# A change to a kernel

A Trainium2 kernel in raw Bass. Each change is traced through the code before it is run; then its result is given, and at the end why.

## The inputs

From the reference program:

~~~python
D_MODEL = 1024
BATCH = 1
SEQ = 512
DEPTH = 2
N_A = DEPTH // 2
N_B = DEPTH - N_A
N_VRES = max(N_A - 1, 0)
HEAD_DIM = 64
N_HEADS = D_MODEL // HEAD_DIM
D_FF = 4 * D_MODEL
DECAY_LORA = 64
AAA_LORA = 64
MV_LORA = 32
GATE_LORA = 160
Q_BLOCK = 128
N_MOD = 6
NORM_EPS = 1e-6
GN_EPS = 64e-5
L2_EPS = 1e-12
CTX_LEN = 256
GRID_W = 64
N_MIXERS = 2
EXPAND = 2
D_INNER = EXPAND * D_MODEL
MLSTM_HEADS = 4
MLSTM_HEAD_DIM = D_INNER // MLSTM_HEADS
CHUNK = 64
CONV_K = 3
FOURIER_GROUPS = 8
FOURIER_GROUP_DIM = D_INNER // FOURIER_GROUPS
N_MLSTM_LAYERS = (DEPTH + 1) // 2
N_FOURIER_LAYERS = DEPTH // 2
LAST_MLSTM = ((DEPTH - 1) // N_MIXERS) * N_MIXERS
EPS = 1e-6
H = MLSTM_HEADS
DH = MLSTM_HEAD_DIM
_drawn_inputs = setup_inputs
def setup_inputs(seed=0):
    out = dict(first_inputs(seed))
    for name, value in second_inputs(seed + 1).items():
        if name != "x":
            out[name + "_2"] = value
    return out
def setup_inputs(seed=0):
    import zlib
    import numpy as np
    out = dict(_drawn_inputs(seed))
    spreads = {}
    factors = {'rw_w1': 8.0,
     'rw_w2': 8.0,
     'rw_kk': 3.925,
     'rw_ka': 3.745,
     'rw_lnw': 4.175,
     'rw_lnb': 6.234,
     'kv_norm_g': 8.0,
     'kv_mod_b': 8.0,
     'kv_kg': 8.0,
     'fx_qg': 8.0,
     'm_conv_b_2': 2.97,
     'm_b_i_2': 8.0}
    for name, (base, spread) in spreads.items():
        noise = np.random.default_rng([zlib.crc32(name.encode()), seed]).standard_normal(out[name].shape)
        drawn = base * np.exp(spread * noise) if base else spread * noise
        out[name] = __import__('jax').numpy.asarray(drawn.astype(out[name].dtype))
    for name, factor in factors.items():
        out[name] = (out[name] * factor).astype(out[name].dtype)
    return out
~~~

## The kernel

This version passes the check below. Parts that the changes do not touch are left out, as marked.

~~~python
from contextlib import ExitStack
import numpy as np
import concourse.bass as bass
from concourse import mybir
F32 = mybir.dt.float32
F32R = mybir.dt.float32r
ACT = mybir.ActivationFunctionType
ALU = mybir.AluOpType
AX = mybir.AxisListType
ds = bass.ds
P = 128
T = 512
D = 1024
KT = D // P
TX = 256
TA = TX + T
NF = 4 * D // P
E2 = 2048
ET = E2 // P
CH = 64
NC = T // CH
BLK = 2048
# ... lines 23 to 27 left out
HALF = 0.6065306597126334
# ... lines 29 to 32 left out
def blocks(w, width=256, kt=8):
    w = np.asarray(w)
    rows, n = w.shape
    b = w.reshape(rows // (P * kt), kt, P, n // width, width).transpose(3, 0, 2, 1, 4)
    b = b.reshape(-1, P, kt * width)
    out = np.zeros((b.shape[0], P, BLK), w.dtype)
    out[:, :, :kt * width] = b
    return out
def padded(w, rows, n):
    out = np.zeros((rows, n), np.asarray(w).dtype)
    out[:w.shape[0], :w.shape[1]] = w
    return out
def stream(x):
    def mlp(i):
        up, down = x["mlp_up"][i], x["mlp_down"][i]
# ... lines 48 to 64 stand in the diff
    seq += [("split", f"mlp0_{j}", b) for j, b in enumerate(mlp(0))]
    kv = x["kv_w"]
    wqg = x["fx_wqg"][0]
    seq += [("split", "kvk", blocks(kv[:, :D])),
            ("split", "kvf", blocks(padded(kv[:, 2 * D:], D, P), P)),
            ("split", "kvv", blocks(kv[:, D:2 * D])),
            ("split", "fq", blocks(wqg)),
            ("split", "fo", blocks(x["fx_wo"][0]))]
    seq += [("split", f"mlp1_{j}", b) for j, b in enumerate(mlp(1))]
    w_in = x["m_w_in_2"][0]
    wif = np.asarray(x["m_w_if_2"][0])
    seq.append(("split", "xm0", blocks(w_in[:, :512])))
    for h in range(4):
        c, after = slice(512 * h, 512 * (h + 1)), slice(512 * (h + 1), 512 * (h + 2))
        gate = np.zeros((1, P, 12, P), wif.dtype)
        for t in range(3):
            for d in range(2):
                part = wif[d, t, c].reshape(4, P, 8).transpose(1, 0, 2)
                gate[0, :, 4 * t:4 * t + 4, 64 * d:64 * d + 4] = part[:, :, :4]
                gate[0, :, 4 * t:4 * t + 4, 64 * d + 32:64 * d + 36] = part[:, :, 4:]
        g = np.zeros((1, P, BLK), wif.dtype)
        g[:, :, :12 * P] = gate.reshape(1, P, -1)
        if h < 3:
            seq.append(("split", f"xm{h + 1}", blocks(w_in[:, after])))
        seq += [("split", f"q{h}", blocks(x["m_w_q_2"][0, h], 512, 4)),
                ("split", f"k{h}", blocks(x["m_w_k_2"][0, h], 512, 4)),
                ("raw", f"gate{h}", g)]
    f_in = x["f_w_in_2"][0]
    seq += [("split", "o", blocks(w_in[:, E2:2 * E2])),
            ("split", "z", blocks(w_in[:, 2 * E2:])),
            ("split", "mo", blocks(x["m_w_out_2"][0])),
            ("split", "fu", blocks(f_in[:, :E2])),
            ("split", "fz", blocks(np.asarray(f_in)[:, E2 + folded_channels()])),
            ("split", "fo2", blocks(np.asarray(x["f_w_out_2"][0])[folded_channels()]))]
    return seq
def turned_blocks(w):
    w = np.asarray(w)
    return w.T.reshape(-1, 2, P, D).transpose(0, 2, 1, 3).reshape(-1, P, 2 * D)
def vectors(x):
# ... lines 104 to 112 left out
    v["w0"], v["a0"] = cols(x["rw_w0"][0]), cols(x["rw_a0"][0])
# ... lines 114 to 129 left out
def constants():
# ... lines 131 to 140 left out
    c["keep"] = np.tile(np.arange(T) % CH != 0, (P, 1))
# ... lines 142 to 182 left out
        at = 0
# ... lines 184 to 187 left out
class Dry:
# ... lines 189 to 191 left out
    tensor_copy = tensor_reduce = reciprocal = memset = dma_start = then_inc = wait_ge = nop = _same
    tensor_tensor_scan = affine_select = _same
class Engine:
# ... lines 195 to 209 left out
    def last(self):
        return self.latest, self.book.base.get(self.latest, 0) + self.made[self.latest]
# ... lines 212 to 225 left out
        def at(start, step, i):
            return {s: start.get(s, 0) + (i * step[s] if step[s] else 0) for s in step}
# ... lines 228 to 235 left out
    def inc(self):
        self.made += 1
        return self.handle, 1
# ... lines 239 to 241 left out
    def at(self, n):
        return self.handle, self.base + n
# ... lines 244 to 273 left out
def program(nc, A, out, plan, vat, cat):
    ctx = ExitStack()
    with ctx:
        book = Book(nc, ctx)
        PE, AC, VE, GP, SP = book.engines
        sem = book.sem
        signal = book.flag
# ... lines 281 to 301 left out
        def tiles(name, at, n=None, dt=F32, shape=None):
            shape = shape or [P, n, T]
            words = int(np.prod(shape[1:]))
            assert at * T + words <= NT * T, (name, at, words, NT)
            if name not in named:
                named[name] = nc.alloc_sbuf_tensor_at(name, shape, dt, offset=off0 + at * 2048)
            return named[name]
        ps = ctx.enter_context(nc.psum_tensor("ps", [P, 8, 512], F32))
        def V(name, i=None, n=1):
            at, width = vat[name]
            return vec[:, at:at + width] if i is None else vec[:, at + i:at + i + n]
        def C(name):
            at, width = cat[name]
            return con[:, at:at + width]
        ident, ones, head = C("ident"), C("ones"), C("head")
        raws = [kind for kind, _, n in plan for _ in range(n)]
        seqno, firsts, n_split, n_raw = [], {}, 0, 0
# ... lines 319 to 361 left out
        def split_weights(pool, upto):
            upto = min(upto, n_split)
            while sent["pool"] < upto:
# ... lines 365 to 371 left out
                def one(k, i):
# ... lines 373 to 376 left out
                    pool.tensor_tensor(whi[:, s], wraw[:, f], C("zero").broadcast_to([P, BLK]), ALU.add).then_inc(sem("w_high"), 1)
# ... lines 378 to 397 left out
        acc_ready = sem("acc_ready")
        acc_free = [sem(f"acc_free{b}") for b in range(NACC)]
        turn = {"acc": 0, "banks": NACC}
        def block_of(e, q, i, xhi, xlo, nk, width, tokens=((0, T),), k0=0, first=True, final=True, m0=0, mn=None,
                     open_bank=None, tell=True, bank_free=None, tile_ready=None):
            s = q % SPL
            wh = whi[:, s, :nk * width].rearrange("p (k c) -> p k c", k=nk)
            wl = wlo[:, s, :nk * width].rearrange("p (k c) -> p k c", k=nk)
            e.wait_ge(w_split, q + i + 1)
            told = not tell
            for m in range(width // P if mn is None else mn):
                for a, (t0, nt) in enumerate(tokens):
                    if open_bank is None or first:
                        b = turn["acc"] % turn["banks"]
                        turn["acc"] += 1
                        for w in (bank_free() if bank_free else PE.again(acc_free[b])):
                            e.wait_ge(*w)
                        if open_bank is not None:
                            open_bank[m] = b
                    else:
                        b = open_bank[m]
                    mc = slice((m0 + m) * P, (m0 + m + 1) * P)
                    for k in range(nk):
                        if tile_ready and m == 0 and a == 0:
                            e.wait_ge(*tile_ready(k))
                        passes = ((wh, xhi), (wh, xlo), (wl, xhi))
                        for j, (w, x) in enumerate(passes):
                            o = e.matmul(ps[:, b, :nt], w[:, k, mc], x[:, k0 + k, t0:t0 + nt],
                                         start=first and k == 0 and j == 0,
                                         stop=final and k == nk - 1 and j == 2)
                            if not told:
                                o.then_inc(w_used, 1)
                                told = True
                    if final:
                        o.then_inc(*PE.up(acc_ready))
        def block_by_tile(e, q, xhi, xlo, tile_ready, tokens=((0, T),), bank_free=None):
# ... lines 434 to 497 left out
        def root(e, rooted, at=7):
            e.activation(stat[:, 0], ps[:, at, :4], ACT.Sqrt, bias=C("epsn"), scale=1.0 / D).then_inc(*rooted.inc())
        def inverse_root(e, rooted, inverted):
            e.wait_ge(*rooted.at(1))
            e.reciprocal(stat[:, 1], stat[:, 0]).then_inc(*inverted.inc())
        def spread_root(e, inverted, spread):
# ... lines 504 to 507 left out
            o.then_inc(*spread.inc())
        def norm_of_x(gain, shift, fresh=True):
            rooted, inverted, spread = signal("rooted"), signal("inverted"), signal("root_spread")
# ... lines 511 to 520 left out
            def on_dve(e):
                if fresh:
                    inverse_root(e, rooted, inverted)
                    e.wait_ge(*spread.at(1))
# ... lines 525 to 535 left out
        def gains(e, j, g, scale):
            e.scalar_tensor_tensor(coef[:, j], scale, 1.0, g, ALU.add, ALU.mult).then_inc(*VE.up(sem("dve")))
# ... lines 538 to 540 left out
        with nc.Block() as block:
            squared, summed = signal("x_squared"), signal("square_summed")
            rooted, inverted, spread = signal("rooted"), signal("inverted"), signal("root_spread")
# ... lines 544 to 559 left out
            def _(pool):
                for k, name in enumerate(LAGGED):
# ... lines 562 to 576 left out
            def _(pe):
# ... lines 578 to 580 left out
                spread_root(pe, inverted, spread)
            @block.vector
            def _(dve):
# ... lines 584 to 592 left out
                dve.wait_ge(*VE.last())
                dve.wait_ge(*VE.need(sem("vec_loaded"), 16))
                dve.tensor_tensor(mod[0][:, :16], mod[0][:, :16], V("modb0", 0, 16), ALU.add).then_inc(*VE.up(chain))
        small_sb = tiles("small_sb", 73, shape=[P, T])
        stay, one_ka = small_sb[:, :6 * KT], small_sb[:, 192:192 + KT]
        kk_inv = small_sb[:, 64:192].rearrange("p (a g) -> p a g", g=64)
# ... lines 599 to 612 stand in the diff
            turn["banks"] = 3
            scaled, shifted = signal("x_scaled"), signal("x_shifted")
            own_part, mixed = signal("own_part_made"), signal("mixed")
            mix_high, mix_ready = signal("mix_high"), signal("mix_ready")
            hid_high, hid_ready = signal("hid_high"), signal("hid_ready")
            kk_squared, kk_summed = signal("kk_squared"), signal("kk_summed")
# ... lines 619 to 625 stand in the diff
                return V("pair", 5 * k)
            def read_done(n):
                s = acc_free[n % 3]
                return s, book.base.get(s, 0) + n // 3 + 1
            @block.sync
            def _(sp):
                load_weights(sp, ahead(*rwkv_inputs)[0] - 1)
            @block.gpsimd
            def _(pool):
                split_weights(pool, ahead(*rwkv_inputs)[1] - 1)
            @block.tensor
            def _(pe):
                def full(name, n, width, j, after=lambda i: None):
                    buf, first = mix_to[j], KT * MIX_ORDER.index(j)
                    for i in range(n):
                        if i == 0 and width == 256:
                            block_by_tile(pe, firsts[name][1], buf[0], buf[1], lambda k: [mix_ready.at(first + k + 1)])
                        else:
                            block_of(pe, firsts[name][1] + i, 0, buf[0], buf[1], KT, width,
# ... lines 645 to 650 stand in the diff
                            o = pe.matmul(ps[:, 7, 16 * t + 2 * k:16 * t + 2 * k + 2], ksq[:, k % 2, P * t:P * t + P],
# ... lines 652 to 658 stand in the diff
                            o = pe.matmul(ps[64 * h:64 * h + 64, 3, P * t:P * t + P],
# ... lines 660 to 677 stand in the diff
                    dve.scalar_tensor_tensor(x_sb[:, k], x_sb[:, k], coef[:, 0, k:k + 1], ps[:, 7], ALU.mult,
                                             ALU.mult).then_inc(*scaled.inc())
                def mixing(n):
                    j, k = mixes[n]
                    dve.wait_ge(*own_part.at(n + 1))
                    if n >= 2:
                        dve.wait_ge(*mix_ready.at(n - 1))
                    dve.scalar_tensor_tensor(ps[:, 5 + n % 2], hpad[:, k, :T], V(f"mu{j}", k), ps[:, 3 + n % 2],
                                             ALU.mult, ALU.add).then_inc(*mixed.inc())
                def mix_low(n):
                    j, k = mixes[n]
                    dve.wait_ge(*mix_high.at(n + 1))
                    dve.tensor_tensor(mix_to[j][1][:, k], ps[:, 5 + n % 2], mix_to[j][0][:, k].bitcast(F32),
                                      ALU.subtract).then_inc(*mix_ready.inc())
                def mixing_all(j, done):
                    if done:
                        dve.wait_ge(*VE.need(acc_ready, done))
                    first = KT * MIX_ORDER.index(j)
                    for n in range(first, first + KT):
                        mixing(n)
                        if n > first:
                            mix_low(n - 1)
                    mix_low(first + KT - 1)
                def hidden_low(n, x, lo, hi):
                    dve.wait_ge(*hid_high.at(n + 1))
                    dve.tensor_tensor(lo, x, hi.bitcast(F32), ALU.subtract).then_inc(*hid_ready.inc())
                def stepped(o):
# ... lines 705 to 714 stand in the diff
                    def chunked(z):
                        return z.rearrange("p (c t) -> p c t", t=CH)
                    dve.wait_ge(*kk_spread.at(g + 1))
                    if g:
                        dve.wait_ge(*decayed.at(2 * g))
                    else:
                        dve.wait_ge(*small.at(4))
                    dve.scalar_tensor_tensor(ps[:, 5], kx, kkw(g), ps[:, 3], ALU.mult, ALU.mult).then_inc(*decayed.inc())
                    dve.wait_ge(*gain_made.at(g + 1))
                    dve.tensor_tensor(ps[:, 6], ps[:, 4], kx, ALU.mult).then_inc(*keys_made.inc())
                    dve.wait_ge(*decays.at(2 * (g + 1)))
                    dve.wait_ge(*decayed.at(2 * g + 1))
                    n = stepped(dve.scalar_tensor_tensor(chunked(w_sb[:, g]), chunked(ps[:, 5]), -1.0, before, ALU.mult,
# ... lines 728 to 735 stand in the diff
                    dve.wait_ge(*step.at(m))
                    dve.tensor_tensor(ax, ps[:, 5], en[:, g % 2], ALU.mult).then_inc(*decayed.inc())
                gains(dve, 0, V("nmix0"), mod[0][:, 8:16])
                mu0 = vat["mu0"][0]
                dve.tensor_scalar(stay, vec[:, mu0:mu0 + 6 * KT], -1.0, 1.0, ALU.mult, ALU.add).then_inc(*small.inc())
                dve.tensor_scalar(one_ka, V("pair")[:, 1::5], -1.0, 1.0, ALU.mult, ALU.add).then_inc(*small.inc())
                dve.wait_ge(*VE.last())
                for k in range(3):
                    scale(k)
                for n in range(KT):
                    mixing(n)
                    if n + 3 < KT:
                        scale(n + 3)
# ... lines 749 to 752 left out
                mixing_all(4, 0)
                mixing_all(5, KT)
                for n in range(2):
                    rr = slice(64 * n, 64 * n + 64)
                    hidden_low(n, hid[rr, 0], hidl[rr, 0], hidh[rr, 0])
# ... lines 758 to 776 stand in the diff
                def shift(k):
                    act.wait_ge(*scaled.at(k + 1))
                    act.activation(hpad[:, k, 1:], x_sb[:, k], ACT.Identity, bias=mod[0][:, k:k + 1]).then_inc(*shifted.inc())
                def keep():
                    j, k = mixes[parts_made[0]]
                    if parts_made[0] < KT:
                        act.wait_ge(*shifted.at(k + 1))
                    act.activation(ps[:, 3 + parts_made[0] % 2], hpad[:, k, 1:], ACT.Copy,
                                   scale=stay[:, KT * j + k:KT * j + k + 1]).then_inc(*own_part.inc())
                    parts_made[0] += 1
                def round_mix():
                    n = highs[0]
                    act.wait_ge(*mixed.at(n + 1))
                    act.activation(mix_to[mixes[n][0]][0][:, mixes[n][1]], ps[:, 5 + n % 2], ACT.Copy).then_inc(*mix_high.inc())
                    highs[0] += 1
                def high(n):
                    for _ in range(n):
                        if parts_made[0] < len(mixes):
                            keep()
                        round_mix()
                def read_out(dst, func, bias=0.0, rows=slice(0, P)):
                    b = bank()
                    act.wait_ge(*AC.need(acc_ready))
                    act.activation(dst, ps[rows, b], func, bias=bias).then_inc(*AC.up(acc_free[b]))
                def hidden(x, func, hi, rows=slice(0, P)):
                    read_out(x, func, rows=rows)
                    act.wait_ge(*AC.last())
                    act.activation(hi, x, ACT.Copy).then_inc(*hid_high.inc())
                def hidden_half(n, func):
                    rr = slice(64 * n, 64 * n + 64)
                    hidden(hid[rr, 0], func, hidh[rr, 0], rr)
                def decays_of(g):
                    if g:
                        act.wait_ge(*keys_made.at(g))
                    act.activation(ps[:, 4], a_sb[:, g], ACT.Identity, bias=one_ka[:, g:g + 1],
                                   scale=V("pair", 5 * g + 1)).then_inc(*gain_made.inc())
# ... lines 813 to 824 stand in the diff
                    if k:
                        keep()
                    if k >= 2:
                        round_mix()
                high(2)
                for k in range(KT):
                    high(2)
                    read_out(r_sb[:, k], ACT.Copy)
                high(4)
                hidden_half(0, ACT.Tanh)
                high(4)
                hidden_half(1, ACT.Copy)
                high(KT)
                act.wait_ge(*hid_ready.at(2))
# ... lines 839 to 844 stand in the diff
                    act.wait_ge(*AC.last())
# ... lines 846 to 862 stand in the diff
        tt = annex[:, 8:10].rearrange("p a (s t) -> p (a s) t", t=32)
        tn = annex[:, 10:12].rearrange("p a (s t) -> p (a s) t", t=32)
        tmp = annex[:, 12]
        t11 = [annex[:, 13:15].rearrange("p a t -> p (a t)"), arena[:, 69:71].rearrange("p a t -> p (a t)")]
        d_blk, d_inv, d_turn = (nc.dram_tensor(n, (2, P, 1024), F32, kind="Internal").ap()
                                for n in ("d_blk", "d_inv", "d_turn"))
        d_vb = nc.dram_tensor("d_vb", (P, KT, T), F32, kind="Internal").ap()
        def plane(first, second):
            return lambda p: first + p if p < 4 else second + p - 4
# ... lines 872 to 910 left out
        for i, (name, reader) in enumerate(order):
# ... lines 912 to 914 left out
        before = {name: order[i - 7][0] for i, (name, _) in enumerate(order) if i >= 7}
        phase_start()
        with nc.Block() as block:
# ... lines 918 to 972 left out
            def _(pool):
                def stepped(o):
                    o.then_inc(*inverse_step.inc())
                    pool.wait_ge(*inverse_step.at(inverse_step.made))
                for hf in HALVES:
                    pool.wait_ge(*blk_in.at(16 * (hf + 1)))
                    for s in range(1, 31):
                        n = 31 - s
                        part = tmp[:, :s * n].rearrange("p (i j) -> p i j", j=n)
# ... lines 982 to 990 left out
            def _(pe):
# ... lines 992 to 1074 left out
                def corrected(p):
                    begin(("FG", p, 0), ("FG", p, 1), after=(("T12", p // 2),))
                    step = AT_t(p) - AV_t(p)
# ... lines 1078 to 1086 left out
                def transfer(p):
                    begin(("EP", p, 0), ("EP", p, 1), after=(("FG", p, 0), ("FG", p, 1)))
                    step = BT_t(p) - RB_t(p)
# ... lines 1090 to 1194 left out
            def _(act):
# ... lines 1196 to 1198 left out
                def copied(unit, dst):
                    act.activation(dst, source(unit), ACT.Copy).then_inc(*by_act.inc())
# ... lines 1201 to 1210 left out
                def back(d):
                    for u in (2 * d, 2 * d + 1):
                        copied(("AV", u), arena[:, AV_t(u)])
                    for name, to in (("GKV", GK_t), ("YV", YV_t)):
                        for c2 in range(2):
                            src = source((name, d, c2)).rearrange("p (a c t) -> p a c t", a=2, t=CH)
                            act.activation(by_chunk(to(2 * d), c2), src, ACT.Copy).then_inc(*by_act.inc())
# ... lines 1218 to 1234 left out
                def y_squares(hf):
# ... lines 1236 to 1243 left out
                    act.activation(of_half(yinv[:, 0]), of_half(ps[:, 7, 64:128]), ACT.Sqrt, bias=C("epsg"),
                                   scale=1.0 / 64).then_inc(*y_rooted.inc())
# ... lines 1246 to 1257 left out
            def _(dve):
                def stepped(o):
                    o.then_inc(*own_step.inc())
                    dve.wait_ge(*own_step.at(own_step.made))
# ... lines 1262 to 1277 left out
                def front(p):
                    step = RB_t(p) - A_t(p)
# ... lines 1280 to 1290 left out
                def transfer(p):
                    for c2 in range(2):
                        src = source(("EP", p, c2)).rearrange("p (c a t) -> p c a t", a=2, t=CH)
                        rx = by_chunk(49 + p, c2, 1)[:, 0]
                        dve.tensor_tensor(rx, src[:, :, 0], rx, ALU.add).then_inc(*own_step.inc())
# ... lines 1296 to 1327 left out
                def y_inverse(hf):
# ... lines 1329 to 1331 left out
                    dve.reciprocal(of_half(yinv[:, 1]), of_half(yinv[:, 0])).then_inc(*y_inverted.inc())
# ... lines 1333 to 1371 left out
        def linear(e, name, xhi, xlo, part=(0, None), nk=8, width=256, **kw):
# ... lines 1373 to 1414 left out
        with nc.Block() as block:
# ... lines 1416 to 1440 left out
            def _(act):
# ... lines 1442 to 1444 left out
                for k in range(KT):
                    act.wait_ge(*AC.need(acc_free[k % NACC]))
                    act.activation(hh[:, k], yg[:, k % 2], ACT.Copy).then_inc(*AC.up(sem("rounded")))
# ... lines 1448 to 1452 left out
            def _(dve):
# ... lines 1454 to 1463 left out
                for k in range(KT + 1):
                    if k < KT:
                        b = bank()
                        if k >= 2:
                            dve.wait_ge(*VE.last())
                        dve.wait_ge(*VE.need(acc_ready))
                        dve.tensor_tensor(yg[:, k % 2], ps[:, b], r_sb[:, k], ALU.mult).then_inc(*VE.up(acc_free[b]))
# ... lines 1471 to 1478 left out
                dve.scalar_tensor_tensor(gate, gate, 1.0, V("modb0", 16, 8), ALU.add, ALU.add).then_inc(*VE.up(chain))
                dve.wait_ge(*VE.last())
                dve.wait_ge(*VE.need(sem("x_again"), 16))
                for m in range(KT):
# ... lines 1483 to 1489 left out
                    if m == 4:
                        dve.wait_ge(*cond_used.at(12))
                        dve.tensor_tensor(mod[0][:, 24:40], mod[0][:, 24:40], V("modb0", 24, 16), ALU.add).then_inc(*VE.up(chain))
                        dve.wait_ge(*VE.last())
# ... lines 1494 to 1507 left out
        def mlp_phase(layer, gain_no, context=False):
# ... lines 1509 to 1511 left out
            with nc.Block() as block:
# ... lines 1513 to 1544 left out
                def cond_ends(dve):
# ... lines 1546 to 1551 left out
                    dve.wait_ge(*VE.last())
# ... lines 1553 to 1561 left out
                def context_squares(act):
# ... lines 1563 to 1567 left out
                    act.activation(cstat[:, 0], ps[:, 6, :2], ACT.Sqrt, bias=C("epsn"), scale=1.0 / D).then_inc(*c_rooted.inc())
# ... lines 1569 to 1607 left out
                def _(act):
                    def up_tile(n):
# ... lines 1610 to 1617 left out
                        act.activation(midh[n // KT % 2][:, n % KT], rsq[:, n % 4], ACT.Copy).then_inc(*mid_high.inc())
# ... lines 1619 to 1648 left out
                def _(dve):
# ... lines 1650 to 1661 left out
                    for at, (what, q) in enumerate(order):
                        if at == len(order) - 1:
                            if context:
                                dve.wait_ge(*c_rooted.at(1))
                                dve.reciprocal(cstat[:, 1], cstat[:, 0]).then_inc(*c_inverted.inc())
# ... lines 1667 to 1670 left out
                        if layer == 0 and at == 2:
# ... lines 1672 to 1675 left out
                            dve.wait_ge(*VE.last())
# ... lines 1677 to 1690 left out
        with nc.Block() as block:
# ... lines 1692 to 1710 left out
            def _(act):
                norm_act(act)
                for k in range(KT):
                    b = bank()
                    act.wait_ge(*AC.need(acc_ready))
                    act.activation(kk_sb[:, k], ps[:, b], ACT.Copy).then_inc(*AC.up(acc_free[b]))
                b = bank()
                act.wait_ge(*AC.need(acc_ready))
                act.activation(f16[:, 0], ps[:16, b], ACT.Identity, bias=V("fb")[:16]).then_inc(*AC.up(acc_free[b]))
                act.wait_ge(*AC.last())
                act.activation(f16[:, 1], f16[:, 0], ACT.Abs).then_inc(*AC.up(sem("f_z")))
                act.wait_ge(*AC.last())
                act.activation(f16[:, 1], f16[:, 1], ACT.Exp, scale=-1.0).then_inc(*AC.up(sem("f_z")))
                act.wait_ge(*AC.last())
                act.activation(f16[:, 1], f16[:, 1], ACT.Ln, bias=1.0).then_inc(*AC.up(sem("f_z")))
            @block.vector
            def _(dve):
# ... lines 1728 to 1733 left out
                dve.wait_ge(*VE.last())
                dve.tensor_tensor(f16[:, 2], f16[:, 2], f16[:, 1], ALU.subtract).then_inc(*VE.up(chain))
                dve.wait_ge(*VE.last())
                dve.tensor_tensor_scan(f16[:, 0], f16[:, 3], f16[:, 2], 0.0, ALU.mult, ALU.add).then_inc(*VE.up(chain))
                dve.wait_ge(*VE.last())
# ... lines 1739 to 1784 left out
        with nc.Block() as block:
# ... lines 1786 to 1802 left out
            def _(act):
                def root_of(j):
                    act.wait_ge(*summed.at(KT * (j + 1)))
                    act.activation(lengths[:, j], ps[:16, 5 + j], ACT.Sqrt, bias=C("epsn")[:16],
                                   scale=1.0 / 64).then_inc(*rooted.inc())
                def high_of(j):
                    act.wait_ge(*inverted.at(j + 1))
                    act.activation(rms_split[:16, j], lengths[:, j], ACT.Copy).then_inc(*root_high.inc())
# ... lines 1811 to 1814 left out
                act.activation(pick_r[:], C("pick"), ACT.Copy).then_inc(*picked.inc())
# ... lines 1816 to 1818 left out
                act.activation(f_split[:16, 0], fneg[:], ACT.Copy).then_inc(*f_high.inc())
# ... lines 1820 to 1828 left out
            def _(dve):
# ... lines 1830 to 1832 left out
                def inverse_of(j):
                    dve.wait_ge(*rooted.at(j + 1))
                    dve.reciprocal(lengths[:, j], lengths[:, j]).then_inc(*inverted.inc())
# ... lines 1836 to 1855 left out
        with nc.Block() as block:
# ... lines 1857 to 1859 left out
            inverse, spread = signal("sum_inverse"), signal("sum_spread")
# ... lines 1861 to 1864 left out
            def _(pe):
                def scale(i):
# ... lines 1867 to 1902 left out
                def spread_sums(i):
# ... lines 1904 to 1910 left out
                    o.then_inc(*spread.inc())
# ... lines 1912 to 1927 left out
            def _(act):
# ... lines 1929 to 1938 left out
                def copy(n):
# ... lines 1940 to 1943 left out
                    act.activation(ptr[g % 2][:, 0:t + 1, P * t:P * t + P],
                                   ps[:, 3 + n % 2, :P * (t + 1)].rearrange("p (s t) -> p s t", t=P),
                                   ACT.Copy).then_inc(*copied.inc())
                def round_of(i):
                    act.wait_ge(*weighted.at(i + 1))
                    act.activation(oh[:, i], otile[:], ACT.Copy).then_inc(*rounded.inc())
# ... lines 1950 to 1959 left out
            def _(dve):
# ... lines 1961 to 1970 left out
                def inverse_of(i):
                    dve.wait_ge(*raised.at(8 * i + 8))
                    if i >= 2:
                        dve.wait_ge(*spread.at(i - 1))
                    dve.reciprocal(sums[:, i % 2 + 2], sums[:, i % 2]).then_inc(*inverse.inc())
# ... lines 1976 to 1980 left out
                def weigh(i):
                    dve.wait_ge(*spread.at(i + 1))
                    dve.wait_ge(*gated.at(i + 1))
                    dve.tensor_tensor(otile[:], otile[:], ps[:, 6], ALU.mult).then_inc(*weighted.inc())
                def part(i):
                    dve.wait_ge(*rounded.at(i + 1))
                    dve.tensor_tensor(ol[:, i], otile[:], oh[:, i].bitcast(F32), ALU.subtract).then_inc(*parted.inc())
# ... lines 1988 to 2054 left out
        with nc.Block() as block:
# ... lines 2056 to 2059 left out
            rooted, inverted, spread = signal("rooted"), signal("inverted"), signal("root_spread")
# ... lines 2061 to 2135 left out
            def _(act):
                def read_out(dst, n, **kw):
                    b = bank()
                    act.wait_ge(*AC.need(acc_ready))
                    act.activation(dst, ps[:, b, :n], ACT.Copy, **kw).then_inc(*AC.up(acc_taken))
# ... lines 2141 to 2143 left out
                def silu(h, m):
                    act.wait_ge(*AC.need(sem("conv_done")))
                    act.activation(xc[:, m % 2], xc[:, m % 2], ACT.Silu,
                                   bias=V("convb", 4 * h + m)).then_inc(*AC.up(sem("silu")))
                    act.wait_ge(*AC.last())
                    act.dma_start(d_x[h, :, m], xc[:, m % 2, LAT]).then_inc(*AC.up16(sem(f"skip_sent{m % 2}")))
                    act.activation(xch[:, m], xc[:, m % 2], ACT.Copy).then_inc(*AC.up(sem("xc_high")))
                def round_h(n):
                    src, gain, norm, shift, k, part, width = h_of(n)
                    act.wait_ge(*scaled.at(n + 1))
                    act.activation(h2h[:, k, part], ps[:, 4 + n % 2, :width], ACT.Identity, bias=shift).then_inc(*rounded.inc())
# ... lines 2155 to 2193 left out
            def _(dve):
                def scale_h(n):
                    src, gain, norm, shift, k, part, width = h_of(n)
# ... lines 2197 to 2200 left out
                def part_h(n):
                    src, gain, norm, shift, k, part, width = h_of(n)
# ... lines 2203 to 2213 left out
                dve.wait_ge(*spread.at(1))
# ... lines 2215 to 2224 left out
                dve.wait_ge(*VE.last())
                def conv(h, m):
# ... lines 2227 to 2232 left out
                    def add(kh, kw, dst, src, s=chain):
                        dve.wait_ge(*VE.last())
# ... lines 2235 to 2270 left out
        with nc.Block() as block:
# ... lines 2272 to 2280 left out
            def _(dve):
                def step(o, s=None):
# ... lines 2283 to 2328 left out
        with nc.Block() as block:
# ... lines 2330 to 2341 left out
            def _(pe):
                def spread(i, n):
                    if n == 0 and i >= 2:
                        pe.wait_ge(*PE.need(sem("h_dev")))
                    if n >= 2 or (i == 1 and n == 0):
                        pe.wait_ge(*PE.need(sem("spread_taken"), 1 if n else 2))
                    rr = slice(32 * (n // 2), 32 * (n // 2) + 4)
                    one = ident[rr, 32 * (n // 2) + i:32 * (n // 2) + i + 1].broadcast_to([4, P])
                    pe.matmul(ps[:, 6 + n % 2], one, nrow[rr, n % 2], start=True, stop=True).then_inc(*PE.up(sem("spread")))
# ... lines 2351 to 2395 left out
            def _(act):
                def spread_taken(n):
                    act.wait_ge(*AC.need(sem("spread")))
# ... lines 2399 to 2423 left out
                for i in range(HM):
# ... lines 2425 to 2449 left out
                    act.activation(dev[:, 0], ps[:, 7], ACT.Sqrt, bias=C("epsn"),
                                   scale=1.0 / 512).then_inc(*AC.up(sem("h_dev")))
# ... lines 2452 to 2454 left out
            def _(dve):
                def step(o, s=None):
# ... lines 2457 to 2766 left out
        with nc.Block() as block:
            rooted, inverted, spread = signal("rooted"), signal("inverted"), signal("root_spread")
# ... lines 2769 to 2800 left out
~~~

## The check

Each version is built for the chip and then run in the instruction-level simulator with its race detector on. The run must end, and the outputs must be finite and agree with the reference within bounds. A version can fail by a data race, a semaphore race, a deadlock, NaN or inf, wrong values, a read of memory that it has not written, or a refusal by the build. The simulator fills memory that was never written with NaN and refuses most reads of bytes that still belong to an earlier tile.

## Change 1, to the kernel above

~~~diff
--- before.py
+++ after.py
@@ -48,17 +48,17 @@
         u = [blocks(up[:, D * q:D * (q + 1)]) for q in range(4)]
         d = [blocks(down[D * q:D * (q + 1)]) for q in range(4)]
         return [u[0], u[1], d[0], u[2], d[1], u[3], d[2], d[3]]
-    lora_w = np.zeros((1, P, BLK), np.float32)
+    lora_w, lora_a = np.zeros((1, P, BLK), np.float32), np.zeros((1, P, BLK), np.float32)
     lora_w[0, :64, :D] = x["rw_w2"][0]
-    lora_w[0, 64:, D:] = x["rw_a2"][0]
+    lora_a[0, 64:, :D] = x["rw_a2"][0]
     a1 = np.zeros((D, P), np.float32)
     a1[:, 64:] = x["rw_a1"][0]
     seq = [("split", "wr", blocks(x["rw_wr"][0])),
-           ("split", "w1", blocks(padded(x["rw_w1"][0], D, P), P)),
-           ("split", "a1", blocks(a1, P)),
+           ("split", "w1a1", blocks(np.concatenate([padded(x["rw_w1"][0], D, P), a1], 1))),
            ("split", "g1", blocks(padded(x["rw_g1"][0], D, 256))),
+           ("split", "w2", lora_w),
            ("split", "wk", blocks(x["rw_wk"][0])),
-           ("split", "w2a2", lora_w),
+           ("split", "a2", lora_a),
            ("split", "wv", blocks(x["rw_wv"][0])),
            ("split", "g2", blocks(padded(x["rw_g2"][0], 256, D), D, 2)),
            ("split", "wo", blocks(x["rw_wo"][0]))]
@@ -599,14 +599,14 @@
         hid, hidh, hidl = tiles("hid", 0, 1), tiles("hidh", 2, 1, F32R), tiles("hidl", 3, 1, F32R)
         hidg, ksq = tiles("hidg", 0, 2), tiles("ksq", 0, 2)
         sgh, sgl = tiles("sgh", 4, 2, F32R), tiles("sgl", 6, 2, F32R)
-        cum, en = tiles("cum", 8, 2), tiles("en", 13, 2)
+        cum, en = tiles("cum", 65, KT), tiles("en", 13, 2)
         ep = tiles("ep", 10, shape=[P, 2, NC, CH + 1])
         wend = fixed("wend", [P, NC * KT])
         arena = tiles("arena_all", 0, NT)
         w_sb, a_sb, r_sb, k_sb, v_sb = (arena[:, 33 + 8 * j:41 + 8 * j] for j in range(5))
         A_, B_, C_ = ((tiles(f"mixh{n}", at, KT, F32R), tiles(f"mixl{n}", at + 8, KT, F32R))
                       for n, at in (("a", 17), ("b", 33), ("c", 57)))
-        rwkv_inputs = ("wr", "w1", "a1", "g1", "wk", "w2a2", "wv")
+        rwkv_inputs = ("wr", "w1a1", "g1", "w2", "wk", "a2", "wv")
         MIX_ORDER = (0, 1, 4, 5, 2, 3)
         phase_start()
         with nc.Block() as block:
@@ -619,7 +619,7 @@
             kk_rooted, kk_inverted, kk_spread = signal("kk_rooted"), signal("kk_inverted"), signal("kk_spread")
             gain_made, keys_made, scanned = signal("gain_made"), signal("keys_made"), signal("scanned")
             decays, decayed, step = signal("decays_made"), signal("tile_decayed"), signal("own_step")
-            small, r_copied, r_scaled = signal("small_tables"), signal("r_copied"), signal("r_scaled")
+            small = signal("small_tables")
             mixes = [(j, k) for j in MIX_ORDER for k in range(KT)]
             mix_to = dict(zip(MIX_ORDER, (A_, B_, C_, A_, B_, A_)))
             def kkw(k):
@@ -645,6 +645,8 @@
                                      tile_ready=(lambda k: mix_ready.at(first + k + 1)) if i == 0 else None)
                         after(i)
                 def kk_sums(*tiles_):
+                    if tiles_[0]:
+                        pe.wait_ge(*kk_rooted.at(tiles_[0] // 2))
                     for k in tiles_:
                         pe.wait_ge(*kk_squared.at(k + 1))
                         for t in range(4):
@@ -652,7 +654,9 @@
                                           head[:, 0:P:64], start=True, stop=True)
                         o.then_inc(*kk_summed.inc())
                 def spread(g):
-                    pe.wait_ge(*(kk_inverted.at(1) if g == 0 else decayed.at(2 * g - 1)))
+                    pe.wait_ge(*kk_inverted.at(g // 2 + 1))
+                    if g:
+                        pe.wait_ge(*decayed.at(2 * g - 1))
                     for t in range(4):
                         for h in range(2):
                             c = 16 * t + 2 * g + h
@@ -660,18 +664,24 @@
                                           kk_inv[:, 1, c:c + 1].broadcast_to([P, CH]), ident, start=True, stop=True)
                     o.then_inc(*kk_spread.inc())
                 full("wr", 4, 256, 0)
-                full("w1", 1, P, 1)
-                full("a1", 1, P, 4)
+                for n, j in enumerate((1, 4)):
+                    buf, first = mix_to[j], KT * MIX_ORDER.index(j)
+                    block_of(pe, firsts["w1a1"][1], 0, buf[0], buf[1], KT, 256, m0=n, mn=1, tell=n == 0,
+                             tile_ready=lambda k: mix_ready.at(first + k + 1))
                 full("g1", 1, 256, 5)
+                pe.wait_ge(*hid_ready.at(2))
+                block_of(pe, firsts["w2"][1], 0, hidh, hidl, 1, BLK, mn=KT)
                 full("wk", 4, 256, 2, lambda i: kk_sums(2 * i - 2, 2 * i - 1) if i else None)
-                pe.wait_ge(*hid_ready.at(2))
-                for g in range(KT):
-                    block_of(pe, firsts["w2a2"][1], 0, hidh, hidl, 1, BLK, m0=g, mn=1, tell=g == 0)
-                    block_of(pe, firsts["w2a2"][1], 0, hidh, hidl, 1, BLK, m0=8 + g, mn=1, tell=False)
-                    if g == 2:
-                        kk_sums(6, 7)
                 spread(0)
-                full("wv", 4, 256, 3, lambda i: [spread(g) for g in (2 * i + 1, 2 * i + 2) if g < KT])
+                block_of(pe, firsts["a2"][1], 0, hidh, hidl, 1, BLK, mn=KT)
+                kk_sums(6, 7)
+                spread(1)
+                for n in range(KT):
+                    buf, first = mix_to[3], KT * MIX_ORDER.index(3)
+                    block_of(pe, firsts["wv"][1] + n // 2, 0, buf[0], buf[1], KT, 256, m0=n % 2, mn=1, tell=n % 2 == 0,
+                             tile_ready=None if n else lambda k: mix_ready.at(first + k + 1))
+                    if n + 2 < KT:
+                        spread(n + 2)
             @block.vector
             def _(dve):
                 def scale(k):
@@ -705,10 +715,15 @@
                     o.then_inc(*step.inc())
                     return step.made
                 def scan(g):
-                    dve.wait_ge(*read_done(20 + 2 * g))
-                    if g >= 2:
-                        dve.wait_ge(*decays.at(2 * (g - 1)))
-                    dve.tensor_tensor_scan(cum[:, g % 2], C("keep"), w_sb[:, g], 0.0, ALU.mult, ALU.add).then_inc(*scanned.inc())
+                    dve.wait_ge(*read_done(12 + g))
+                    dve.tensor_tensor_scan(cum[:, g], C("keep"), cum[:, g], 0.0, ALU.mult, ALU.add).then_inc(*scanned.inc())
+                def inverse_lengths(j):
+                    def part(x):
+                        return x.rearrange("p (t g) -> p t g", g=16)[:, :, 4 * j:4 * j + 4]
+                    dve.wait_ge(*kk_rooted.at(j + 1))
+                    n = stepped(dve.tensor_scalar(part(kk_inv[:, 0]), part(kk_inv[:, 0]), 1e-12, None, ALU.max))
+                    dve.wait_ge(*step.at(n))
+                    dve.reciprocal(part(kk_inv[:, 1]), part(kk_inv[:, 0])).then_inc(*kk_inverted.inc())
                 def decay(g):
                     kx, ax, rx = k_sb[:, g], a_sb[:, g], r_sb[:, g]
                     before, at = ep[:, g % 2, :, :CH], ep[:, g % 2, :, 1:]
@@ -728,8 +743,7 @@
                                                          ALU.mult))
                     dve.wait_ge(*keys_made.at(g + 1))
                     stepped(dve.tensor_tensor(kx, ps[:, 6], en[:, g % 2], ALU.mult))
-                    dve.wait_ge(*r_copied.at(g + 1))
-                    dve.tensor_tensor(chunked(rx), chunked(ps[:, 7]), at, ALU.mult).then_inc(*r_scaled.inc())
+                    stepped(dve.tensor_tensor(chunked(rx), chunked(rx), at, ALU.mult))
                     dve.wait_ge(*step.at(n))
                     m = stepped(dve.tensor_tensor(ps[:, 5], ps[:, 5], ax, ALU.mult))
                     stepped(dve.tensor_copy(wend[:, NC * g:NC * g + NC], ep[:, g % 2, :, CH]))
@@ -758,19 +772,17 @@
                 mixing_all(2, 1)
                 for n in range(2):
                     hidden_low(2 + n, hidg[:, n], sgl[:, n], sgh[:, n])
+                for g in range(KT):
+                    scan(g)
                 mixing_all(3, 3)
                 for b in range(2):
                     dve.memset(ep[:, b, :, 0:1], 1.0).then_inc(*small.inc())
-                scan(0)
-                scan(1)
-                dve.wait_ge(*kk_rooted.at(1))
-                n = stepped(dve.tensor_scalar(kk_inv[:, 0], kk_inv[:, 0], 1e-12, None, ALU.max))
-                dve.wait_ge(*step.at(n))
-                dve.reciprocal(kk_inv[:, 1], kk_inv[:, 0]).then_inc(*kk_inverted.inc())
+                inverse_lengths(0)
+                inverse_lengths(1)
                 for g in range(KT):
                     decay(g)
-                    if g + 2 < KT:
-                        scan(g + 2)
+                    if g < 2:
+                        inverse_lengths(g + 2)
             @block.scalar
             def _(act):
                 parts_made, highs = [0], [0]
@@ -813,12 +825,9 @@
                     act.wait_ge(*scanned.at(g + 1))
                     if g >= 2:
                         act.wait_ge(*decayed.at(2 * (g - 1)))
-                    if g:
-                        act.wait_ge(*r_scaled.at(g))
-                    act.activation(ps[:, 7], r_sb[:, g], ACT.Copy).then_inc(*r_copied.inc())
-                    c = cum[:, g % 2].rearrange("p (c t) -> p c t", t=CH)
+                    c = cum[:, g].rearrange("p (c t) -> p c t", t=CH)
                     act.activation(ep[:, g % 2, :, 1:], c, ACT.Exp, scale=-HALF).then_inc(*decays.inc())
-                    act.activation(en[:, g % 2], cum[:, g % 2], ACT.Exp, scale=HALF).then_inc(*decays.inc())
+                    act.activation(en[:, g % 2], cum[:, g], ACT.Exp, scale=HALF).then_inc(*decays.inc())
                 act.wait_ge(*small.at(2))
                 for k in range(KT):
                     shift(k)
@@ -839,6 +848,13 @@
                 for n in range(2):
                     hidden(hidg[:, n], ACT.Sigmoid, sgh[:, n])
                 act.wait_ge(*hid_ready.at(4))
+                def root_lengths(j):
+                    def part(x):
+                        return x.rearrange("p (t g) -> p t g", g=16)[:, :, 4 * j:4 * j + 4]
+                    act.wait_ge(*kk_summed.at(2 * j + 2))
+                    act.activation(part(kk_inv[:, 0]), part(ps[:, 7, :64]), ACT.Sqrt).then_inc(*kk_rooted.inc())
+                for g in range(KT):
+                    read_out(cum[:, g], ACT.Sigmoid, V("w0", g))
                 for k in range(KT):
                     high(1)
                     read_out(k_sb[:, k], ACT.Copy)
@@ -846,17 +862,21 @@
                     if k >= 2:
                         act.wait_ge(*kk_summed.at(k - 1))
                     act.activation(ksq[:, k % 2], k_sb[:, k], ACT.Square, scale=kkw(k)).then_inc(*kk_squared.inc())
+                    if k % 2 and k >= 3:
+                        root_lengths(k // 2 - 1)
                 for g in range(KT):
-                    read_out(w_sb[:, g], ACT.Sigmoid, V("w0", g))
                     read_out(a_sb[:, g], ACT.Sigmoid, V("a0", g))
-                    if g == 4:
-                        act.wait_ge(*kk_summed.at(KT))
-                        act.activation(kk_inv[:, 0], ps[:, 7, :64], ACT.Sqrt).then_inc(*kk_rooted.inc())
-                decays_of(0)
+                    if g == 0:
+                        act.wait_ge(*AC.last())
+                        decays_of(0)
+                act.wait_ge(*AC.last())
+                root_lengths(3)
+                decays_of(1)
                 for g in range(KT):
-                    if g + 1 < KT:
-                        decays_of(g + 1)
+                    act.wait_ge(*decays.at(2 * g + 2))
                     read_out(v_sb[:, g], ACT.Copy)
+                    if g + 2 < KT:
+                        decays_of(g + 2)
         annex = nc.alloc_sbuf_tensor_at("annex", [P, 16, T], F32, offset=ring_at)
         tb = [arena[:, 16], annex[:, 15]]
         yinv, ysq = tiles("yinv", 73, shape=[P, 2, 64]), tiles("ysq", 17, 2)
~~~

### Trace

1. Hunks in order.
 - `stream`: `w1` and `a1` become one block `w1a1`; `w2a2` becomes `w2` (rows 0-63) and `a2` (rows 64-127); `w2` moves ahead of `wk`.
 - Tiles: `cum` moves from slots 8-9 to 65-72; `rwkv_inputs` lists the new block names.
 - Signals `r_copied`, `r_scaled` go.
 - PE: `kk_sums` waits on `kk_rooted`, `spread` on `kk_inverted.at(g // 2 + 1)`; new order wr, w1a1, g1, w2, wk, spread(0), a2, sums 6-7, spread(1), wv with spreads.
 - DVE: in-place `scan`, `inverse_lengths(j)` for four groups, r scaled in SBUF, scans ahead of `mixing_all(3, 3)`.
 - ACT: no copy of r into bank 7; `root_lengths(j)`; `cum` read out before k; `a_sb`; v with a wait on `decays`.

2. Weights. `np.concatenate([padded(...), a1], 1)` is [1024, 256], hence one block with kt 8 and width 256. In `block_of`, `m0=n, mn=1` selects columns 0-127, then 128-255. `a1` fills only columns 64-127 of its half, so its rows of the output are 64-127, which `hidden_half(1)` reads. `w2` and `a2` use width 2048, nk 1, mn 8: columns 0-1023, where both matrices stand. The other 64 rows of weight are zero, and `hidh` is complete after `hid_ready.at(2)`. `tell=n == 0` gives one `w_used` increment per block; there are still three blocks where three stood. The body of `ahead` is left out.

3. Accumulator numbering: wr 0-7, w1 8, a1 9, g1 10-11, w2 12-19, wk 20-27, a2 28-35, wv 36-43. ACT reads r, hid twice, hidg twice, cum, k, a, v: the same order. `read_done(12 + g)` names w2 tile g, as the old `20 + 2 * g` named its tile after wk. The DVE counts stay 8, 9, 12: wr frees A, w1 frees B, g1 frees A again. All match.

4. Does `cum` at 65-72 meet other data? `mixl` of C is 65-72 and `v_sb` is `arena[:, 65:73]`. C is used for j=4 only. ACT writes `cum[0]` after `acc_ready` of accumulator 12, and matmuls complete in program order, so a1's reads are finished. `v_sb[g]` lands on `cum[g]`; its last readers are the two Exps in `decays_of(g)`, and `act.wait_ge(*decays.at(2 * g + 2))` stands before that read-out. The scan's write was awaited through `scanned.at(g + 1)`. Closed.

5. The in-place scan takes and writes the identical pattern `cum[:, g]`, so each element is read before its own replacement. Its input was ordered by `acc_free`, incremented by the very activation that wrote it. `rx` in place has the same pattern on both sides; `decays.at(2 * (g + 1))` precedes it, and ACT wrote `r_sb` long before. Operands are SBUF fp32 over all 128 partitions, so they start in one quadrant.

6. Bank 7: can the Sqrt meet a PE write? PE sums tiles 0,1, then for 2,3 waits `kk_rooted.at(1)`; `root_lengths(0)` waits `kk_summed.at(2)`. Tiles 4,5 wait rooted 2, tiles 6,7 rooted 3. Every read is thus fenced on both sides. Columns: tile k writes 16t+2k and +1, so pair j fills 16t+4j to +3, exactly `4 * j:4 * j + 4`. The `start=True` flags clear bits, not data, by the Trainium skill's PSUM page, so earlier sums remain. The copy of r into this bank is gone.

7. Does this new handshake stop anything? ACT at k=3 has summed 2 (PE, after wk block 1), then roots 0. PE block 2 needs reads of tiles 1 and 2 for its banks, done by then; sums 2,3 need squared 3,4 and rooted 1. ACT k=5 needs summed 4 and roots 1. PE block 3 needs reads of tiles 3 and 4; sums 4,5 wait rooted 2. ACT k=7 needs summed 6 and roots 2. PE spread(0) waits inverted 1. No cycle.

8. DVE before that: the scans wait on ACT's `cum` reads, which need only w2, whose PE wait is `hid_ready.at(2)`, reached before `mixing_all(2, 1)`. ACT's `high(1)` for j=3 comes after the `cum` reads, and DVE's `mixing_all(3, 3)` after the scans. wk needs only j=2. Then the memsets, inverses 0 and 1 (rooted 1, 2). Moves on.

9. Decay chain. decay(0) needs spread(0), gain 1 and decays 2; ACT makes them after `a_sb[0]`, which needs a2 tile 0, issued after spread(0). PE ends a2, needs squared 8 and rooted 3, sums 6,7, then spread(1) on `decayed.at(1)`. ACT drains a2, roots 3 on summed 8, then `decays_of(1)` on keys_made 1. inverse 2 lies before decay(1), inverse 3 after it. Middle trip: PE tile 2 then spread(4) waits inverted 3 and decayed 7; decay(3)'s first multiply follows decay(2), whose gain 3 comes after v[0]. Last: spread(7) after tile 5 waits decayed 13, needing decay(5) complete and `decays_of(5)`, issued after v[3]. Tile 7 needs v[4]. Each dependence points backwards, so no deadlock.

10. Banks 3, 4, 5. spread(0) writes bank 3 after inverted 1, which DVE raises after the last `mix_low`, itself behind all mixing. `decays_of(0)` writes bank 4 after ACT waited `mixed.at(48)` in its last `round_mix`. Later writes of bank 4 wait `keys_made.at(g)`, those of bank 3 `decayed.at(2 * g - 1)`. Bank 5 starts after both readers of mix 46 are done.

11. `ep` column 0: scanning now precedes the memsets, so `scanned` no longer covers them. Could ACT's Exp run beside a memset? Bytes are disjoint, and ACT's `a_sb[0]` comes after PE's spread(0), hence after inverted 1, hence after the memsets on DVE. Reuse of `ep` and `en` keeps `decayed.at(2 * (g - 1))`, raised by the last operation of decay(g-2), after the r multiply in the same queue.

12. Same-engine reads: `decays_of(0)` and `decays_of(1)` each stand behind `AC.last()`, the acc_free increment of the latest `a_sb` read-out, covering earlier ones on a strict FIFO. Tensor max to reciprocal has `step.at(n)`.

13. `kk_inv` is now touched by three engines at once: PE reads column 16t of group 0 while DVE may write group 1's columns 16t+4 to +7. The bytes are disjoint, and each group is ordered rooted → inverted → spread. Only a detector working on enclosing ranges would object; nothing printed says it does.

14. `w_sb` is now written first by decay over B's high half, after `kk_spread`, hence after wk. a2 reads `hidh`, `hidl` in slots 2 and 3; `hidg` and `ksq` use 0-1 only.

15. Weighing: no fault found. The riskiest new access is v's write onto `cum`, closed by `act.wait_ge(*decays.at(2 * g + 2))`. What remains is the interleaved `kk_inv` groups and the unseen `ahead`. The forecast is a pass.

Verdict before the run: it passes the check (chance of passing: 84 in 100).

### Result

The version passed the check.

## Why change 1 passed

A near version failed with a data race:

~~~text
RaceCondition: Single-core race (core 0)
READ(arena_all_234) without proper synchronization with prior op WRITE(arena_all_234) which is Activation instruction #160, but this READ is only synchronized with Activation instructions through #157.
Prior Instruction I-1948 : ACT Activation wait:S[acc_ready]>=29 out=[dt.float32@arena_all_234_set+20992:[[37888, 128], [1, 512]]] in=[dt.float32@ps_set+512:[[4096, 128], [1, 512]], dt.float32@vec_sb_set+248:[[532, 128], [1, 1]], 1, 0] func=ActivationFunctionType.Sigmoid  update:S[acc_free1]++1
[cut]
~~~

From that version to this one:

~~~diff
--- before.py
+++ after.py
@@ -868,8 +868,11 @@
                     read_out(a_sb[:, g], ACT.Sigmoid, V("a0", g))
                     if g == 0:
+                        act.wait_ge(*AC.last())
                         decays_of(0)
+                act.wait_ge(*AC.last())
                 root_lengths(3)
                 decays_of(1)
                 for g in range(KT):
+                    act.wait_ge(*decays.at(2 * g + 2))
                     read_out(v_sb[:, g], ACT.Copy)
                     if g + 2 < KT:
~~~

The tightest place is `decays_of(0)`, now issued right after `read_out(a_sb[:, 0], ...)` on the same engine. The read-out writes `a_sb[:, 0]` and `act.activation(ps[:, 4], a_sb[:, g], ACT.Identity, ...)` reads it. The added `act.wait_ge(*AC.last())` under `if g == 0:` makes the read wait for that read-out's `acc_free` increment.

The near version lacks this wait. Its message names the write: offset 20992 is 41 × 512, and slot 41 is `a_sb[:, 0]`. `acc_ready` >= 29 and `acc_free1` fit accumulator 28, the first a2 tile. The message does not name the reader, but the printed code leaves only `decays_of(0)`. The other reader of `a_sb[:, 0]` in this block is `decay(0)` on the Vector engine, and it first waits on `gain_made.at(1)`, which `decays_of(0)` raises after the write #160. The count fits too: back from #160 stand `root_lengths(2)`, the Square of k = 7 and, as #157, the read-out of `k_sb[:, 7]`, which the `act.wait_ge(*AC.last())` before that Square covers.

Before the change, `decays_of(0)` stood after all the `w_sb` and `a_sb` read-outs. Their `acc_ready` waits came from matmuls that had waited on `acc_free` of the tile three earlier, so `a_sb[:, 0]` was already covered.

The rule comes from the message: a read must be synchronized with the earlier write even on one engine. The Trainium skill's VectorE page says likewise that same-engine order does not make read-after-write safe there.

The other two added waits were not isolated by any run.

On a chip. No chip run of this version is shown, and a pass in the simulator leaves that open.

The trace in hindsight. Step 12 decided it: `decays_of(0)` stands behind `AC.last()`, the same wait whose absence raced in the near version. The recounts hold: accumulator 28 for the first a2 tile, `decayed` 13 for the last spread, 48 mixes. Step 15 named v's write onto `cum` as the riskiest access; the near message points at `a_sb[:, 0]` instead, and whether the `decays` wait is needed was not run alone. The pass settles for the checker the two doubts left open in step 15: the interleaved `kk_inv` groups of step 13, and the left-out body of `ahead` from step 2. Step 13 rested on a guess about the detector's ranges.

To carry over. When a reader is moved directly behind its producer on the same ScalarE queue, check for a wait on the producer's own increment: the old distance may have supplied that order through later `acc_ready` and `acc_free` waits.
